# A change to a kernel

A Trainium2 kernel in Tile. Each change is traced through the code before it is run; then its result is given, and at the end why.

## The inputs

From the reference program:

~~~python
D_MODEL = 1024
BATCH = 1
SEQ = 1024
DEPTH = 1
CHUNK = 64
N_META = 16
EPS = 1e-6
ATT_HEADS = 8
ATT_KV_HEADS = 2
ATT_HEAD_DIM = 64
WINDOW = 128
WINDOW_CHUNKS = WINDOW // CHUNK
GLA_HEADS = 4
GLA_DK = 64
GLA_DV = 128
GLA_GATE_RANK = 16
GLA_GATE_TEMP = 16.0
D_FF = 2816
ATT_Q = ATT_HEADS * ATT_HEAD_DIM
ATT_KV = ATT_KV_HEADS * ATT_HEAD_DIM
GLA_QK = GLA_HEADS * GLA_DK
GLA_V = GLA_HEADS * GLA_DV
SPLITS = (ATT_Q, ATT_KV, ATT_KV, GLA_QK, GLA_QK, GLA_V, GLA_V, GLA_GATE_RANK, D_MODEL, D_MODEL)
D_IN = ATT_Q + 2 * ATT_KV + 2 * GLA_QK + 2 * GLA_V + GLA_GATE_RANK + 2 * D_MODEL
kernel_name = "hybrid_swa_sink_alibi_gla_macaron_meta"
_drawn_inputs = setup_inputs
def setup_inputs(seed: int = 0) -> dict:
    key = jax.random.key(seed)
    ks = jax.random.split(key, 24)
    f32 = jnp.float32
    def nrm(k, shape, scale):
        return jax.random.normal(k, shape, f32) * scale
    def gain(k, shape):
        return 1.0 + 0.02 * jax.random.normal(k, shape, f32)
    return {
        "x": nrm(ks[0], (BATCH, SEQ, D_MODEL), 1.0),
        "meta_tokens": nrm(ks[1], (N_META, D_MODEL), 1.0),
        "ffn1_norm": gain(ks[2], (DEPTH, D_MODEL)),
        "ffn1_w_gate": nrm(ks[3], (DEPTH, D_MODEL, D_FF), D_MODEL ** -0.5),
        "ffn1_w_up": nrm(ks[4], (DEPTH, D_MODEL, D_FF), D_MODEL ** -0.5),
        "ffn1_w_down": nrm(ks[5], (DEPTH, D_FF, D_MODEL), D_FF ** -0.5),
        "mix_norm": gain(ks[6], (DEPTH, D_MODEL)),
        "w_in": nrm(ks[7], (DEPTH, D_MODEL, D_IN), D_MODEL ** -0.5),
        "gla_gate_w": nrm(ks[8], (DEPTH, GLA_GATE_RANK, GLA_QK), GLA_GATE_RANK ** -0.5),
        "gla_gate_b": nrm(ks[9], (DEPTH, GLA_QK), 0.1),
        "gla_out_norm": gain(ks[10], (DEPTH, GLA_DV)),
        "att_sinks": nrm(ks[11], (DEPTH, ATT_HEADS), 1.0),
        "w_branch_att": nrm(ks[12], (DEPTH, ATT_Q, D_MODEL), ATT_Q ** -0.5),
        "w_branch_gla": nrm(ks[13], (DEPTH, GLA_V, D_MODEL), GLA_V ** -0.5),
        "w_out": nrm(ks[14], (DEPTH, D_MODEL, D_MODEL), D_MODEL ** -0.5),
        "ffn2_norm": gain(ks[15], (DEPTH, D_MODEL)),
        "ffn2_w_gate": nrm(ks[16], (DEPTH, D_MODEL, D_FF), D_MODEL ** -0.5),
        "ffn2_w_up": nrm(ks[17], (DEPTH, D_MODEL, D_FF), D_MODEL ** -0.5),
        "ffn2_w_down": nrm(ks[18], (DEPTH, D_FF, D_MODEL), D_FF ** -0.5),
        "final_norm": gain(ks[19], (D_MODEL,)),
    }
def setup_inputs(seed=0):
    import zlib
    import numpy as np
    out = dict(_drawn_inputs(seed))
    spreads = {}
    factors = {'ffn1_norm': 5.711,
     'mix_norm': 4.098,
     'gla_gate_b': 3.993,
     'gla_out_norm': 8.0,
     'att_sinks': 64.0,
     'ffn2_norm': 20.742,
     'final_norm': 8.045}
    for name, (base, spread) in spreads.items():
        noise = np.random.default_rng([zlib.crc32(name.encode()), seed]).standard_normal(out[name].shape)
        drawn = base * np.exp(spread * noise) if base else spread * noise
        out[name] = __import__('jax').numpy.asarray(drawn.astype(out[name].dtype))
    for name, factor in factors.items():
        out[name] = (out[name] * factor).astype(out[name].dtype)
    return out
~~~

## The kernel

This version passes the check below. Parts that the changes do not touch are left out, as marked.

~~~python
from contextlib import ExitStack
import concourse.bass as bass
import concourse.tile as tile
from concourse import mybir
from concourse.masks import make_identity
from concourse._compat import with_exitstack
F32 = mybir.dt.float32
F32R = mybir.dt.float32r
BF16 = mybir.dt.bfloat16
U32 = mybir.dt.uint32
I32 = mybir.dt.int32
AF = mybir.ActivationFunctionType
ALU = mybir.AluOpType
PSUM = bass.MemoryType.PSUM
P = 128
# ... lines 16 to 33 left out
):
# ... lines 35 to 85 left out
        def raw(self, views, eng=None):
            pool = self.rs[self.j % len(self.rs)]
            self.j += 1
            raw = pool.tile([P, 1024], F32, tag="raw", name="raw")
# ... lines 90 to 92 left out
        def cut(self, raw, cols=1024, eng=None, pinned=False):
# ... lines 94 to 103 left out
    ALLROWS = slice(0, P)
# ... lines 105 to 113 left out
    NAMES = [n for _, _, n in PRODUCTS]
# ... lines 115 to 120 left out
        return r_main.tile([P, 1024], F32, tag="raw", name="raw")
# ... lines 122 to 129 left out
    class Seven:
# ... lines 131 to 157 left out
        def plain_raw(self, views, raw=None):
# ... lines 159 to 162 left out
        def plain_cut(self, raw, eng=None, whole=True):
# ... lines 164 to 171 left out
        def plain_weights(self, views, raw=None):
# ... lines 173 to 228 left out
        def pump(self):
            free = not self.pending
            if self.pending:
                self.pending.pop(0)()
# ... lines 233 to 331 left out
        def two_features(self, f):
# ... lines 333 to 352 left out
            h0, h1 = slice(0, q), slice(q, 2 * q)
# ... lines 354 to 374 left out
            def between():
                pump()
                if steps:
                    steps.pop(0)()
# ... lines 379 to 425 left out
        def down(self, h_src):
            self.h = [[None] * 2 for _ in range(KT)]
# ... lines 428 to 436 left out
            for step in range(2 * NG):
                half = step % 2
                last = step == 2 * NG - 1
                for i, (r, c) in enumerate(WHERE):
# ... lines 441 to 450 left out
                    w = made.pop(0)
# ... lines 452 to 464 left out
                    if step and i in (1, 4):
                        if step > 1:
                            m, c, x = coming.pop(0)
                            nc.vector.tensor_add(self.h[m][c], self.h[m][c], x)
                        if old and not last:
                            m, c = old.pop(0)
# ... lines 471 to 533 left out
    extra = [ffn1.operand(False, "rawx", F32)[:, 0:1024] for _ in range(2)]
# ... lines 535 to 542 left out
    def warm(n):
        for _ in range(n):
# ... lines 545 to 551 left out
    head_raws = [raw_tile() for _ in range(2)]
# ... lines 553 to 573 left out
        a, to = xt[t][0:w, :], xs[0:w, t:t + 1]
# ... lines 575 to 579 left out
    def turn_x(q, m):
        c, c0, n = CH[q]
        sl = slice(m * P, (m + 1) * P)
# ... lines 583 to 594 left out
    def first_put(q, m, ps):
# ... lines 596 to 598 left out
        g, cols = vec[:, G1 + m:G1 + m + 1], slice(c0, c0 + n)
# ... lines 600 to 614 left out
        raw = s_pool.tile([P, WB], F32, tag="s", name="xr")[:, 0:n]
# ... lines 616 to 690 left out
    def later():
        while behind:
            behind.pop(0)()
# ... lines 694 to 705 left out
    def emptied(f, q):
        return lambda: empty(f, q, done.pop((f, q)))
    def out_of(f, q):
        def go():
            rest = head_out(f, q, done.pop((f, q), None))
# ... lines 711 to 753 left out
    def between(n, k):
        if (n, k) in (("T2", 1), ("T2", 3), ("T1", 2), ("T1", 3)):
            ends.pop(0)()
# ... lines 757 to 766 left out
    wo_dram = {x: dram.tile([4, P, 1024], F32, name=f"wo{x}") for _, x, _ in MIXED}
    FIRST = [NF - LAST + f for f in range(LAST)] + [0]
    gu_dram = {f: {x: dram.tile([P, 1024], F32, name=f"gu{f}{x}") for _, x, _ in MIXED} for f in FIRST}
# ... lines 770 to 813 left out
    class Spare:
# ... lines 815 to 819 left out
        def turn(self, free):
            self.now += 1
            for x in self.lanes:
                if x.job is None and self.jobs and x.at <= self.now:
                    what, of = self.jobs.pop(0)
# ... lines 825 to 845 left out
    sqs = [ffn1.operand(True, "sqs", F32) for _ in range(3)]
# ... lines 847 to 885 left out
        for to, at, n in ((c * 512, 0, 512), (S + 8 * c, 512, NM // 2)):
# ... lines 887 to 898 left out
    for c in range(2):
        if c:
            more_sqs = [ffn1.operand(True, "sq2", F32) for _ in range(2)]
# ... lines 902 to 940 left out
    CH_T = [(0, 512), (512, 256), (768, 272)]
# ... lines 942 to 949 left out
    def run_late():
        while late:
            late.pop(0)()
# ... lines 953 to 992 left out
        raw = wt.raw(cols_view(w_in, C_GL, NM))
# ... lines 994 to 1148 left out
    for m in range(-4, 16, 2):
# ... lines 1150 to 1152 left out
        if m == 10:
            later_parts.rest()
            q_raws = [load_q(i, 0, ttile("qr")) for i in range(4)]
        others = [decay(*x) for x in pieces.pop(0)] if m >= KT else []
        xs = {}
        for i in range(7):
# ... lines 1159 to 1165 left out
            gate_evac(m, i, group.product(i, made.pop(0), g8.tops, cols, 0, m), xs)
            if m == 14 and i > 4:
                first_w.append(wt.cut(first_raws[i - 5]))
            if m < KT:
                later_parts.turn(True)
            for o in others:
                next(o, None)
        group, follow = follow, gate_weights(m + 4) if m + 4 < 16 else None
    manual.__exit__(None, None, None)
    g7.close()
    r1.close()
    wt.ws = [w_main]
    def project_units(views, chunks, evac, raw=None, cut=None, k0=0):
        state = {}
        def unit(c0, n):
            if "w" not in state:
                state["w"] = ktiles(cut or wt.cut(raw or wt.raw(views)))
            wh, wl = state["w"]
            ps = bank("pj")
            turned = [[x[(k + k0) % KT] for k in range(KT)] for x in (wh, wl, u_hi, u_lo)]
            mm(ps[:, 0:n], *turned[0:2], *[[t[:, c0:c0 + n] for t in x] for x in turned[2:4]])
            run_late()
            evac(ps, c0, n)
        return [lambda c=c: unit(*c) for c in chunks]
    right = ExitStack()
    qp = right.enter_context(tc.tile_pool(name="qp", bufs=1, side="right", reuse_waits="tile"))
    mix, att = ExitStack(), ExitStack()
    g_pool = mix.enter_context(tc.tile_pool(name="gp", bufs=3))
    ap_ = att.enter_context(tc.tile_pool(name="att", bufs=1, reuse_waits="tile"))
    MB = 18
    KB = P + MB
    W = 3 * 64 + MB
    qs = [qp.tile([P, 16, 256], F32R, tag="qs", name=f"qs{g}", bufs=2, align_bytes=128) for g in range(2)]
    kh = [ap_.tile([P, 8 * KB], F32R, name=f"kh{g}") for g in range(2)]
    kl = ap_.tile([P, 8 * KB], F32R, name="kl")
    vcat = ap_.tile([P, 8 * KB], F32, name="vcat")
    vz = [ap_.tile([P, 3, 7 * 64], F32R, name=f"vz{i}") for i in range(3)]
    bias = ap_.tile([P, 8, W], F32, name="bias")
    def blocks(t):
        return t.rearrange("p (a b) -> p a b", b=KB)
    zero = sml.tile([P, 64], F32, tag="zero", name="zero", bufs=1)
    nc.gpsimd.memset(zero, 0.0)
    for t in (kh[0], kh[1], kl, vcat):
        nc.gpsimd.tensor_copy(blocks(t)[:, :, NM:MB], zero[:, 0:8 * (MB - NM)].rearrange("p (a b) -> p a b", b=MB - NM))
    for t in vz:
        nc.gpsimd.tensor_copy(t[:, :, 320:384], zero.unsqueeze(1).to_broadcast([P, 3, 64]))
    def build_bias():
        sink = sml.tile([P, 8], F32, tag="sink", name="sink", bufs=1)
        nc.gpsimd.dma_start(out=sink, in_=att_sinks.rearrange("o h -> (o h)").partition_broadcast(P))
        for par in range(2):
            ndi = ap_.tile([P, 512], I32, tag="pt", name="ndi", bufs=6)[:, 0:W]
            nd = ap_.tile([P, 512], F32, tag="pt", name="nd", bufs=6)[:, 0:W]
            nb = P if par == 0 else 64
            nc.gpsimd.memset(ndi[:, nb:nb + MB], 0)
            nc.gpsimd.iota(ndi[:, 0:nb], pattern=[[-1, nb]], base=P, channel_multiplier=1)
            nc.gpsimd.iota(ndi[:, nb + MB:W], pattern=[[-1, W - MB - nb]], base=P - nb, channel_multiplier=1)
            nc.gpsimd.tensor_copy(nd, ndi)
            for c0, n in ((0, nb), (nb + MB, W - MB - nb)):
                nc.gpsimd.tensor_scalar(nd[64:P, c0:c0 + n], nd[64:P, c0:c0 + n], -64.0, None, op0=ALU.add)
            pos = ap_.tile([P, 512], F32, tag="pt", name="pos", bufs=6)[:, 0:W]
            nc.gpsimd.tensor_scalar(pos, nd, 0.0, 2.0, op0=ALU.max, op1=ALU.mult)
            nc.gpsimd.tensor_sub(nd, pos, nd)
            for ga in range(4):
                for hh in range(2):
                    hd, rows = 2 * ga + hh, slice(hh * 64, hh * 64 + 64)
                    b = bias[rows, par * 4 + ga, :]
                    nc.gpsimd.tensor_scalar(b, nd[rows, :], -8.0 * 2.0 ** -(hd + 1), None, op0=ALU.mult)
                    nc.gpsimd.tensor_scalar(b[:, nb + NM:nb + NM + 1], sink[rows, hd:hd + 1], 8.0, None, op0=ALU.mult)
                    nc.gpsimd.memset(b[:, nb + NM + 1:nb + MB], NEG)
    build_bias()
    def ev_k(ps, c0, n):
        fr, p0 = min(n, S - c0) // P, c0 // P
        parts = [(lambda t, p: blocks(t)[p, p0:p0 + fr, MB:KB], lambda p: ps[p, 0:fr * P].rearrange("p (a b) -> p a b", b=P))]
        if c0 + n == T:
            parts.append((lambda t, p: blocks(t)[p, :, 0:NM], lambda p: ps[p, n - NM:n].unsqueeze(1).to_broadcast([p.stop - p.start, 8, NM])))
        lo_, hi_ = slice(0, 64), slice(64, P)
        for dst, src in parts:
            for g, own, other in ((0, lo_, hi_), (1, hi_, lo_)):
                nc.scalar.copy(dst(kh[g], own), src(own))
                nc.scalar.copy(dst(kh[g], other), src(own))
                nc.vector.tensor_sub(dst(kl, own), src(own), dst(kh[g], own).bitcast(F32))
    def ev_v(ps, c0, n):
        fr, p0 = min(n, S - c0) // P, c0 // P
# ... lines 1249 to 1256 stand in the diff
            nc.vector.tensor_sub(qs[g][other, ch, i * 64:i * 64 + 64], src, hi.bitcast(F32))
    firsts = [project_units(None, [CH_T[0], CH_T[2], CH_T[1]], e, cut=w, k0=4) for e, w in zip((ev_k, ev_v), first_w)]
# ... lines 1259 to 1267 stand in the diff
    def values(j):
        b = j * KB
        ps = bank("vt")
        nc.tensor.transpose(ps[:, 0:P], vcat[:, b + MB:b + KB], ident)
        nc.tensor.transpose(ps[0:64 + MB, P:2 * P], vcat[:, b:b + MB + 64], ident)
        last = j == 7
        if not last:
            nc.tensor.transpose(ps[0:64 + MB, 2 * P:3 * P], vcat[:, b + MB + 64:b + KB + MB], ident)
        v = vz[j % 3]
        ne = 1 if last else 2
        def dst(rows, k, n, b0, step):
            return v.rearrange("p k (b d) -> p k b d", d=64)[rows, k:k + n, b0:b0 + step + 1:step, :]
        for rows, k, n in ((slice(0, P), 0, 1), (slice(0, 64 + MB), 1, ne)):
            src = ps[rows, k * P:(k + n) * P].rearrange("p (k b d) -> p k b d", b=2, d=64)
            nc.scalar.copy(dst(rows, k, n, 0, 3), src)
            nc.scalar.copy(dst(rows, k, n, 4, 2), src)
            nc.vector.tensor_sub(dst(rows, k, n, 1, 1), src, dst(rows, k, n, 0, 3).bitcast(F32))
    class Att:
        pass
    def scores(c):
        s = Att()
        j, par = c // 2, c % 2
        if c == 0:
            off, w = 0, 64 + MB
        elif c == 1:
            off, w = 0, KB
        else:
            off, w = ((j - 1) * KB + MB, W) if par == 0 else ((j - 1) * KB + MB + 64, W)
        s.w, s.c = w, c
        mx = sml.tile([P, 4], F32, tag="mx", name="mx")
        sm = sml.tile([P, 4], F32, tag="sm", name="sm")
        s.p = ap_.tile([P, 4, W], F32, tag="p", name="p", bufs=2)
        ps = [bank("sp"), bank("sp")]
        for n, (a, g) in enumerate([(a, g) for a in range(2) for g in range(2)] * 2):
            q = qs[g][:, c, a * P:(a + 1) * P]
            o = ps[g][:, a * 256:a * 256 + w]
            if n < 4:
                nc.tensor.matmul(o, q, kh[g][:, off:off + w], start=(a == 0), stop=False, skip_group_check=True)
            else:
                own = slice(g * 64, g * 64 + 64)
                nc.tensor.matmul(o, q[own], kl[own, off:off + w], start=False, stop=True, skip_group_check=True)
        for g in range(2):
            for a in range(2):
                ga = 2 * g + a
                nc.vector.tensor_tensor_reduce(
                    s.p[:, ga, 0:w], ps[g][:, a * 256:a * 256 + w], bias[:, par * 4 + ga, W - w:W], 1.0, -3.0e38,
                    op0=ALU.add, op1=ALU.max, accum_out=mx[:, ga:ga + 1])
        nc.vector.tensor_scalar(mx, mx, -0.125, None, op0=ALU.mult)
        for ga in range(4):
            s.last = nc.scalar.activation(s.p[:, ga, 0:w], s.p[:, ga, 0:w], AF.Exp, bias=mx[:, ga:ga + 1], scale=0.125, accum_out=sm[:, ga:ga + 1])
        nc.vector.reciprocal(sm, sm)
        for ga in range(4):
            nc.vector.tensor_scalar(s.p[:, ga, 0:w], s.p[:, ga, 0:w], sm[:, ga:ga + 1], None, op0=ALU.mult)
        return s
    def turn(s):
        c = s.c
        j, par = c // 2, c % 2
        if par == 0:
            kinds = ([(0, P, j - 1, 0)] if c else []) + [(s.w - 64 - MB, 64 + MB, j, 1)]
        else:
            kinds = ([(0, 64 + MB, j - 1, 2)] if c > 1 else [(0, MB, 0, 1)]) + [(s.w - P, P, j, 0)]
        s.parts = []
        for off, k, vj, vk in kinds:
            ps = bank("tp")
            for ga in range(4):
                nc.tensor.transpose(ps[0:k, ga * P:(ga + 1) * P], s.p[:, ga, off:off + k], ident)
            hi = ap_.tile([P, 512], F32R, tag="pt", name="pth", bufs=6)[0:k, :]
            lo = ap_.tile([P, 512], F32R, tag="pt", name="ptl", bufs=6)[0:k, :]
            split(hi, lo, ps[0:k, :])
            s.parts.append((hi, lo, vz[vj % 3][0:k, vk, :]))
    def attend(s):
        c = s.c
        po = bank("po")
        for g in range(2):
            ops = []
            for hi, lo, v in s.parts:
                cols = slice(g * 256, g * 256 + 256)
                ops += [(v[:, g * P:(g + 1) * P], hi[:, cols]), (v[:, 256 + g * 64:384 + g * 64], lo[:, cols])]
            for n, (a, b) in enumerate(ops):
                nc.tensor.matmul(po[:, g * 256:(g + 1) * 256], a, b, start=(n == 0), stop=(n == len(ops) - 1))
        t, u = ttile("t"), ttile("u")
        groups = ((0, slice(0, 64), slice(64, P)), (1, slice(64, P), slice(0, 64)))
        for g, own, other in groups:
            cols = slice(g * 256, g * 256 + 256)
            nc.scalar.copy(qs[0][own, c, :], po[own, cols])
            nc.scalar.copy(t[own, 0:256], po[other, cols])
        for g, own, other in groups:
            cols = slice(g * 256, g * 256 + 256)
            nc.vector.tensor_sub(u[own, 0:256], po[own, cols], qs[0][own, c, :].bitcast(F32))
        nc.vector.tensor_add(qs[1][:, c, :], u[:, 0:256], t[:, 0:256])
    slots = []
    for i in range(4):
        us = project_units(cols_view(w_in, C_GV + i * P), CH_T, ev_tok(i))
        slots += [us[0:1], us[1:3]]
    for i in range(1, 4):
        slots += [[u] for u in project_units(cols_view(w_in, C_GR + i * P), CH_FR, ev_keep(gr_dram[i]))]
    class Frames:
        def __init__(self, v):
            self.v = v
        def __getitem__(self, i):
            return self.v[:, i[1].start // 64:i[1].stop // 64, :]
    def branch_weights(state, views, k=4):
        raw = wt.raw(views)
        state["w"] = ktiles(wt.cut(raw, pinned=True), 2 * P, k)
    def branch_units(views, y, m0, load, evac, k=4, state=None):
        state = {} if state is None else state
        def unit(m, c0, n):
            if "w" not in state:
                state["w"] = ktiles(wt.cut(wt.raw(views)), 2 * P, k)
            wh, wl = state["w"]
            l = load(m0 + m, c0, n)
            ps = bank("br")
            mm(ps[:, 0:n], [t[:, m * P:(m + 1) * P] for t in wh], [t[:, m * P:(m + 1) * P] for t in wl],
               [t[:, c0:c0 + n] for t in y[0]], [t[:, c0:c0 + n] for t in y[1]])
            evac(ps, m0 + m, c0, n, l)
        return [lambda m=m, c=c: unit(m, *c) for c in CH_FR for m in range(2)]
    def load_a(m, c0, n):
        g = g_pool.tile([P, 512], F32, tag="g", name="ga")
        nc.sync.dma_start(out=g[:, 0:n], in_=gates[m, :, c0:c0 + n])
        return g[:, 0:n]
    def ev_a(ps, m, c0, n, g):
        nc.vector.tensor_mul(g, ps[:, 0:n], g)
        nc.sync.dma_start(out=gates[m, :, c0:c0 + n], in_=g)
    ya = [[Frames(q[:, :, i * 64:i * 64 + 64]) for i in range(4)] for q in qs]
    fill = []
    for m0 in range(0, KT, 2):
        views = [(slice(g * 64, g * 64 + 64), lambda r: r.rearrange("p (k m) -> p k m", k=4),
                  w_branch_att[g * 256:(g + 1) * 256, m0 * P:(m0 + 2) * P].rearrange("(i d) m -> d i m", d=64)) for g in range(2)]
        fill.append(branch_units(views, ya, m0, load_a, ev_a))
    fill = fill[0][0:2] + fill[1][0:2] + fill[0][2:4] + fill[1][2:4] + fill[2] + fill[3]
    slots += [[fill.pop(0), fill.pop(0)] for _ in range(2)]
    cur = scores(0)
# ... lines 1400 to 1405 stand in the diff
        if c < 15:
            nxt = scores(c + 1)
# ... lines 1408 to 1415 stand in the diff
            u()
        attend(cur)
        cur = nxt
    run_late()
    att.close()
    ybs = ExitStack()
    yb_pool = ybs.enter_context(tc.tile_pool(name="yb", bufs=8))
    gla = ExitStack()
    gp = gla.enter_context(tc.tile_pool(name="gla", bufs=2))
    def gtile(name, dt=F32):
        return gp.tile([P, T], dt, tag="b", name=name)
    ins = {}
    for p in range(2):
        for x, src in (("km", scaled_dram["km"][p]), ("qm", scaled_dram["qm"][p]), ("kd", scaled_dram["kd"][p]),
                       ("v", gv_dram[2 * p]), ("qi", scaled_dram["qi"][p]), ("w", gv_dram[2 * p + 1])):
            ins[x, p] = atile(f"g{x}{p}")
            nc.sync.dma_start(out=ins[x, p][:, 0:S], in_=src)
            if x == "kd":
                nc.sync.dma_start(out=ins[x, p][:, S:T], in_=km_dram[p])
    gvm = [gp.tile([NM, P], F32, name=f"gvm{i}", bufs=1) for i in range(4)]
    for i in range(4):
        nc.sync.dma_start(out=gvm[i], in_=gvm_dram[i])
    tri = gp.tile([P, P], F32, name="tri", bufs=1)
    nc.gpsimd.memset(tri, 1.0)
    nc.gpsimd.affine_select(out=tri, in_=tri, pattern=[[1, P]], compare_op=ALU.is_ge, fill=0.0, base=0, channel_multiplier=-1)
    attb = [[[gp.tile([P, P], F32, name=f"attb{p}{k}{i}", bufs=1) for i in range(2)] for k in range(2)] for p in range(2)]
    for t in [t for a in attb for b in a for t in b]:
        nc.gpsimd.memset(t, 0.0)
    ssq = gp.tile([P, 2, 8, 2], F32, name="ssq", bufs=1)
    yb = [[yb_pool.tile([P, S], F32R, tag="yb", name=f"yb{hl}{i}", align_bytes=128) for i in range(4)] for hl in "hl"]
    def by_pair(t, c0=0, n=P):
        return t[:, 0:S].rearrange("p (a b) -> p a b", b=P)[:, :, c0:c0 + n]
    class Gla:
        def __init__(self, p):
            self.p = p
            self.k, self.q, self.qi, self.kd = [ins[x, p] for x in ("km", "qm", "qi", "kd")]
            self.v = [ins["v", p], ins["w", p]]
            self.dec = dec[p]
        def begin(self):
            p, d = self.p, self.kd
            self.kt = gtile(f"kt{p}")
            pm = bank("km")
            nc.tensor.transpose(pm[0:NM, 0:P], d[:, S:T], ident)
            km = gp.tile([NM, P], F32, tag="km", name="km", bufs=2)
            nc.vector.tensor_copy(km, pm[0:NM, 0:P])
            for c0, n in CH_FR:
                pt = bank("kt")
                for i in range(4):
                    nc.tensor.transpose(pt[:, i * P:(i + 1) * P], d[:, c0 + i * P:c0 + (i + 1) * P], ident)
                nc.scalar.copy(self.kt[:, c0:c0 + n], pt)
            self.km = km
            self.o = [atile(f"o{2 * p + i}") for i in range(2)]
        def state(self):
            p, km = self.p, self.km
            self.st = gp.tile([P, P], F32, tag="st", name="st", bufs=4)
            kv_ps = bank("kv")
            for i in range(2):
                nc.tensor.matmul(kv_ps[i * 64:i * 64 + 64, 0:P], km[:, i * 64:i * 64 + 64], gvm[2 * p + i], start=True, stop=True)
            nc.vector.tensor_copy(self.st, kv_ps[:, 0:P])
        def products(self, j):
            c = j * P
            for i in range(2):
                rows = slice(i * 64, i * 64 + 64)
                ps = bank("at")
                nc.tensor.matmul(ps[:, 0:P], self.k[rows, c:c + P], self.q[rows, c:c + P], start=True, stop=True)
                nc.vector.copy_predicated(attb[self.p][j % 2][i], tri.bitcast(U32), ps[:, 0:P])
        def step(self, j):
            p, c = self.p, j * P
            pos = [bank("go")[:, 0:P] for _ in range(2)]
            for i in range(2):
                nc.tensor.matmul(pos[i], attb[p][j % 2][i], self.v[i][:, c:c + P], start=True, stop=False, skip_group_check=True)
            for i in range(2):
                rows = slice(i * 64, i * 64 + 64)
                nc.tensor.matmul(pos[i], self.qi[rows, c:c + P], self.st[rows, :], start=False, stop=True, skip_group_check=True)
            for i in range(2):
                po = pos[i]
                sq = gp.tile([P, P], F32, tag="sq", name="sq", bufs=2)
                nc.scalar.activation(sq[:, 0:P], po, AF.Square, accum_out=ssq[:, p, j, i:i + 1])
                nc.vector.tensor_copy(self.o[i][:, c:c + P], po)
            if j < 7:
# ... lines 1496 to 1501 left out
        def end(self, c):
            pairs = slice(4 * c, 4 * c + 4)
# ... lines 1504 to 1525 left out
    for _ in range(4):
        fill.pop(0)()
    for g in heads:
        g.state()
    for j in range(8):
# ... lines 1531 to 1533 left out
        if j % 2 == 0 and len(fill) > 4:
            fill.pop(0)()
# ... lines 1536 to 1542 left out
    gla_states = [{} for _ in gla_views]
# ... lines 1544 to 1546 left out
    while fill:
        fill.pop(0)()
# ... lines 1549 to 1642 left out
        to = {"T1": "B11", "T3": "B12", "T2": "B22", "T4": "B21"}[name]
# ... lines 1644 to 1662 left out
    def first_tops(ks):
        for k in ks:
            rescale(k, 0)
        xs = [ffn2.operand(True, "tb") for _ in ks]
# ... lines 1667 to 1685 left out
    for n, (i, k) in enumerate(steps):
        kind, _, name = STEPS[i]
        loads[n + AHEAD]()
        fresh = kind not in banks
        if fresh:
            banks[kind] = [bank(f"p{kind}") for _ in range(4)]
        w, x = cut_w.pop((i, k)), wtop[name, k]
# ... lines 1693 to 1699 left out
        while waiting and (i, k) in ((1, 0), (2, 0)):
            waiting.pop(0)()
# ... lines 1702 to 1732 left out
    def head_product(j, i, ps, first, between={}):
# ... lines 1734 to 1736 left out
        w = head_w.pop((j, i))
# ... lines 1738 to 1889 left out
~~~

## The check

Each version is built for the chip and then run in the instruction-level simulator with its race detector on. The run must end, and the outputs must be finite and agree with the reference within bounds. A version can fail by a data race, a semaphore race, a deadlock, NaN or inf, wrong values, a read of memory that it has not written, or a refusal by the build. The simulator fills memory that was never written with NaN and refuses most reads of bytes that still belong to an earlier tile. Tile gives a tile its slot at its first write; tiles of one tag take their slots in the order in which the code first writes them, while other ready work may be reordered; a deadlock over slots is found when the kernel is built.

## Change 1, to the kernel above

~~~diff
--- before.py
+++ after.py
@@ -1249,8 +1249,9 @@
         nc.vector.tensor_copy(blocks(vcat)[:, p0:p0 + fr, MB:KB], ps[:, 0:fr * P].rearrange("p (a b) -> p a b", b=P))
         if c0 + n == T:
             nc.vector.tensor_copy(blocks(vcat)[:, :, 0:NM], ps[:, n - NM:n].unsqueeze(1).to_broadcast([P, 8, NM]))
-    def put_q(i, c, raw):
-        for g, own, other in ((0, slice(0, 64), slice(64, P)), (1, slice(64, P), slice(0, 64))):
+    def put_q(i, c, raw, groups=(0, 1)):
+        for g in groups:
+            own, other = slice(g * 64, g * 64 + 64), slice(64 - g * 64, P - g * 64)
             ch = slice(c * 8, c * 8 + 8)
             hi, src = qs[g][own, ch, i * 64:i * 64 + 64], raw[own, :].rearrange("p (a b) -> p a b", b=64)
             nc.scalar.copy(hi, src)
@@ -1259,9 +1260,9 @@
     for k in range(4):
         for i, x in enumerate(halves_of(k, 1)):
             nc.sync.dma_start(out=x.bitcast(F32), in_=b12_dram[k, i])
+    firsts[0][0]()
     for i in range(4):
         put_q(i, 0, q_raws[i])
-    firsts[0][0]()
     firsts[1][0]()
     firsts[0][1]()
     firsts[1][1]()
@@ -1400,6 +1401,7 @@
     for u in (firsts[0][2], firsts[1][2]):
         u()
     values(0)
+    q_late = []
     for c in range(16):
         nxt = None
         turn(cur)
@@ -1408,8 +1410,10 @@
         if c < 4:
             q_raws.append(load_q(c, 1, g_pool.tile([P, 512], F32, tag="g", name="qr")))
         if 0 < c < 5:
+            q_late += [(c - 1, 1, q_raws[3 + c], (g,)) for g in range(2)]
+        for _ in range(min(len(q_late), 2 if c in (3, 4) else 1)):
             with tc.issue_after(nxt.last.ins):
-                put_q(c - 1, 1, q_raws[3 + c])
+                put_q(*q_late.pop(0))
         if c % 2 == 0 and c < 14:
             values(c // 2 + 1)
         for u in slots[c]:
~~~

### Trace

1. The diff, in order.
 - Hunk 1: `put_q` gains `groups=(0, 1)`. `own` and `other` become arithmetic slices. It touches `qs[0]`, `qs[1]` and `raw`.
 - Hunk 2: `firsts[0][0]()` moves above the four `put_q(i, 0, q_raws[i])`. It touches a "pj" bank, `kh`, `kl`, the `late` list and the ACT and DVE order.
 - Hunk 3: a new list `q_late`.
 - Hunk 4: the second-half `put_q` calls are queued per group and drained one or two a trip. This touches `qs` chunks 8 to 15, the `q_raws[4..7]` tiles in `g_pool` tag "g" (`bufs=3`), and `nxt.last`.

2. Slices of hunk 1. For g=0, `own` is 0:64 and `other` is `slice(64, 128)`. For g=1, `own` is 64:128 and `other` is `slice(0, 64)`. Both pairs equal the removed tuples. With the default groups the body emits the same instructions in the same order. The final subtract reads `src` and `hi`, both on `own`, so its two SBUF inputs start in one quadrant, as the Trainium skill's VectorE page asks. `qs[g]` is written only through its own g, so splitting by g splits neither a hi/lo pair nor a subtract from its copy.

3. Hunk 2: does the moved unit need anything `put_q` writes? The unit reads `cut=w` from `first_w` and `u_hi`, `u_lo`, and writes a "pj" bank. `ev_k` then writes `blocks(t)[p, p0:p0 + fr, MB:KB]` of `kh` and `kl`. None of these is `qs` or `q_raws`. With `CH_T[0]` = (0, 512), `fr` = 4 and `p0` = 0; `c0 + n` = 512 is not T, so the meta part is not written here. The gap columns were zeroed earlier, and the other columns come from later units, still ahead of `scores(0)`. The b12 loads remain in front.

4. Hunk 2: can the move close a slot cycle? `run_late()` now empties `late` before the `put_q` calls that release the four `ttile("qr")` tiles. `ev_k` itself takes no `ttile`. A deferred function that first wrote such a tile could wait on a release written after it. The appends to `late` and the buffer count behind `ttile` are in left-out lines, so this remains a small open risk. Nothing printed shows such an item pending.

5. Hunk 4 by hand. `q_raws` holds 4 tiles before the loop; trip c<4 appends index 4+c, and trip c uses index 3+c, loaded one trip earlier.
 - c=0: the queue is empty, no pop.
 - c=1: two added, one popped: (i=0, g=0). One left.
 - c=2: three, one popped: (0, g1). Two left.
 - c=3: four, two popped: i=1. Two left.
 - c=4: four, two popped: i=2. Two left.
 - c=5: (3, g0). One left.
 - c=6: (3, g1). None left.
 - c=7 to 15: `range(0)`.
 All eight entries run, once each. The list binds `c` and `g` at once, because it is built on the spot.

6. Are chunks 8 to 15 complete before they are read? `scores(8)` is the first reader, through `qs[g][:, c, a * P:(a + 1) * P]` with c=8. It is called in trip 7, after trip 6 has popped the last entry. Up to trip 6 the scores read only chunks up to 7. So every byte has a writer in program order ahead of its first read, and Tile makes that a wait.

7. Could a late put overwrite an attention result? `attend(c)` writes chunk c; through trip 6 that is chunks 0 to 6. Puts write `slice(8, 16)`. These are disjoint. The first printed fill that reads `qs` is in `slots[14]`.

8. Tag "g" with three slots. The tiles are qr0 to qr3, loaded in trips 0 to 3. The fourth needs qr0's slot. qr0's last read is now in trip 2, `(0, g1)`, one trip before qr3's load. At no point after that does a load precede its needed release: qr1 ends in trip 3, qr2 in trip 4, qr3 in trip 6. The next printed "g" tiles are `ga` in `load_a`. Slots 0 to 7 are the value units, 8 to 13 the `ev_keep` units, 14 and 15 the fill, so `ga` begins at trip 14. No cycle in the order shown.

9. `issue_after(nxt.last.ins)` at c=5 and 6: `nxt` is `scores(6)` or `scores(7)`, and `s.last` is set to its fourth Exp on ACT. Only the ACT copies of the put gain the edge. That Exp needs chunk 6 or 7 scores, never the put, so no loop forms. Two `with` blocks in trips 3 and 4 name the same earlier instruction, which is harmless. The DVE subtract follows its copy through `hi`.

10. Weighing. The riskiest changed access is the read of chunk 8 by `scores(8)`; the pop count that empties `q_late` at c=6 closes it. The slot reuse by qr3 is closed by the pop at c=2. Only the unseen contents of `late` leave doubt, as a build-time deadlock. The forecast is a pass.

Verdict before the run: it passes the check (chance of passing: 88 in 100).

### Result

The version passed the check.

## Why change 1 passed

A near version read memory that it had not written, or went out of bounds:

~~~text
RuntimeError: Attempt to read data for sbuf tensor qs1_11304 (id: 1216) accessed memory that's potentially conflicting with
  - x_11131 (line 143, id: 1194)
~~~

From that version to this one:

~~~diff
--- before.py
+++ after.py
@@ -1412,5 +1412,5 @@
         if 0 < c < 5:
             q_late += [(c - 1, 1, q_raws[3 + c], (g,)) for g in range(2)]
-        for _ in range(min(len(q_late), 2 if c == 3 else 1)):
+        for _ in range(min(len(q_late), 2 if c in (3, 4) else 1)):
             with tc.issue_after(nxt.last.ins):
                 put_q(*q_late.pop(0))
~~~

The weakest place is the last deferred write of `qs` against its first reader. In trip 7 `nxt = scores(c + 1)` traces `scores(8)`, whose matmuls read `qs[g][:, c, a * P:(a + 1) * P]` at c=8; the draining loop comes later in the trip. Every queued put must therefore be gone by trip 6. With `2 if c in (3, 4) else 1` the queue after trips 1 to 6 is 1, 2, 2, 2, 1, 0.

The near version pops two only at `c == 3`, so the lengths after trips 1 to 7 are 1, 2, 2, 3, 2, 1, 0. The entry left for trip 7 is `(3, 1, q_raws[7], (1,))`. It writes `qs[1]`, chunks 8 to 15, columns 192:256, after `scores(8)` has been traced with that range in its a=1 operand. Tile cannot make a read wait for a write that comes later in the code, so those bytes still belonged to an earlier tile.

The message names tensor `qs1` as read and `x_11131` as the conflicting tile; `qs1` agrees with the group left over. It does not name the instruction, so chunk 8 as the place is likely. The deciding rule is the check's refusal of bytes that still belong to an earlier tile, with program order from the code. Before the change, whole puts ended in trip 4.

On a chip. No chip run of this version is shown, and a pass in the simulator leaves that open.

The trace in hindsight. The forecast was right. Steps 5 and 6 decided it: the hand-run pop counts reach an empty queue at c=6, and `scores(8)` is placed in trip 7. Recounted, both hold, as do the slot trips in step 8. One clause of step 3 is false: not all the other key columns are written ahead of `scores(0)`, because `firsts[0][2]`, the unit of `CH_T[1]` = (512, 256), runs after `cur = scores(0)`. It is harmless, since that unit writes frames 4 and 5, which `scores(8)` in trip 7 is the first to read. Step 4 rested on left-out lines about `late` and `ttile`; the pass settles that doubt, since a slot cycle would have been found when the kernel was built. The tag "g" ordering in step 8 is settled for the build in the same way.

To carry over. When writes are moved into a queue drained a few per loop trip, count the queue trip by trip and check that the last pop stands in the code before the first read of its bytes, including reads issued a trip ahead such as `scores(c + 1)`.
